# A change to a kernel

A Trainium2 kernel in raw Bass. Each change is traced through the code before it is run; then its result is given, and at the end why.

## The inputs

From the reference program:

~~~python
D_MODEL = 1024
BATCH = 1
SEQ = 128
DEPTH = 2
DEC_BATCH = 1
DEC_SEQ = 512
PAST_LEN = 128
GRID_W = 64
N_EVEN = (DEPTH + 1) // 2
N_ODD = DEPTH // 2
EPS = 1e-6
MIX_W = D_MODEL
FNET_W = MIX_W // 2
FNET_GROUPS = 4
FNET_GW = FNET_W // FNET_GROUPS
CONV_W = MIX_W // 2
CONV_HEADS = 8
SHORT_CONV_K = 3
EVEN_IN = FNET_W + 3 * CONV_W
SSM_INNER = 2 * D_MODEL
SSM_HEADDIM = 64
SSM_HEADS = SSM_INNER // SSM_HEADDIM
SSM_GROUPS = 8
SSM_STATE = 128
SSM_CONV_K = 3
SSM_CHUNK = 128
SSM_CONV_DIM = SSM_INNER + 2 * SSM_GROUPS * SSM_STATE
SSM_IN = SSM_INNER + SSM_CONV_DIM + 2 * SSM_HEADS
PEER_HEADS = 8
PEER_NKEYS = 128
PEER_EXPERTS = PEER_NKEYS * PEER_NKEYS
PEER_TOPK = 16
PEER_DKEY = 256
PEER_BLOCK = 128
kernel_name = "hybrid_fnet_shortconv_ssd_peer_diffusion_step"
~~~

The reference program's inputs, by name, type and shape:

~~~text
x_prompt: float32 [1, 128, 1024]
x_sample: float32 [1, 512, 1024]
c: float32 [1, 1024]
state_ssd_fwd: float32 [1, 1, 32, 64, 128]
state_ssd_bwd: float32 [1, 1, 32, 64, 128]
c_ctx: float32 [1024]
adaln_w: float32 [2, 1024, 6144]
adaln_b: float32 [2, 6144]
norm_mix: float32 [2, 1024]
norm_ffn: float32 [2, 1024]
norm_final: float32 [1024]
even_w_in: float32 [1, 1024, 2048]
even_conv_w: float32 [1, 3, 512]
even_w_out: float32 [1, 1024, 1024]
ssd_w_in: float32 [1, 1024, 6208]
ssd_conv_w: float32 [1, 3, 4096]
ssd_conv_b: float32 [1, 4096]
ssd_dt_bias: float32 [1, 2, 32]
ssd_a_log: float32 [1, 2, 32]
ssd_d: float32 [1, 32]
ssd_norm_w: float32 [1, 2048]
ssd_w_out: float32 [1, 2048, 1024]
peer_w_q: float32 [2, 1024, 2048]
peer_keys: float32 [2, 8, 2, 128, 128]
peer_u: float32 [2, 16384, 1024]
peer_v: float32 [2, 16384, 1024]
~~~

## The kernel

This version passes the check below. Parts that the changes do not touch are left out, as marked.

~~~python
import concourse.bass as bass
from concourse import mybir
from contextlib import ExitStack, contextmanager
# ... lines 4 to 9 stand in the diff
P = 128
D_MODEL = 1024
NCH = D_MODEL // P
SAMPLE, PROMPT = 512, 128
TOK = SAMPLE + PROMPT
TILES = TOK // P
HALF_TOK = TOK // 2
HALVES = (slice(0, HALF_TOK), slice(HALF_TOK, TOK))
# ... lines 18 to 20 left out
SAMPLE_TILES = SAMPLE // P
DEPTH = 2
GRID_W = 64
EPS = 1e-6
MODS = 6
EVEN_IN = 2048
GROUPS = 4
SSM_INNER = 2048
# ... lines 29 to 33 left out
PEER_HEADS = 8
TOPK = 16
ENTRIES = PEER_HEADS * TOPK
KEYS = 128
EXPERT_BLOCKS = 128
DENSE = 448
SPARSE = TOK - DENSE
HALF = P // 2
SPARSE_AT = (SAMPLE, SAMPLE - P)
SPARSE_TILES = len(SPARSE_AT)
DENSE_PARTS = ((SAMPLE - P, HALF), (0, P), (P, P), (2 * P, P))
UNITS = ENTRIES + ENTRIES // 2
# ... lines 46 to 54 stand in the diff
SH1, SC1, G1, SH2, SC2, G2 = range(MODS)
N_ADALN = MODS * NCH
N_FIRST = 2 * NCH
N_EVEN_IN = EVEN_IN // P
N_EVEN_OUT = NCH
N_WQ = 2048 // P
EARLY_OF = (14, 14, 14, 14, 16)
EXP_AT = 11
EARLY = sum(EARLY_OF)
# ... lines 64 to 85 left out
    def __init__(self, sem):
        self.sem, self.base, self.k = sem, 0, 0
    def did(self, ins):
        self.k += 1
        return ins.then_inc(self.sem, 1)
# ... lines 91 to 100 left out
def bcast(ap, axis, n):
    v = ap.unsqueeze(axis)
    shape = list(v.shape)
# ... lines 104 to 116 stand in the diff
    def gates(self, a, b):
        parts = []
        if a < ENTRIES:
            parts.append((a, min(b, ENTRIES), self.all_gates[:, 0, a:min(b, ENTRIES)]))
        if b > ENTRIES:
# ... lines 122 to 127 stand in the diff
        d = [("dot", u) for u in range(dots, dots + n_dots)]
# ... lines 129 to 133 left out
def hybrid_trunk(nc, stream, keys, wdt, xin, cols_d, rows_d, masks_d, dft_d, state_in, cond_rows, ada_rows, u0, u1, v0, v1, norm_w_rows, y_out, state_out,
# ... lines 135 to 142 stand in the diff
            return ctx.enter_context(nc.semaphore(name))
        xT = sb("xT", [P, NCH, TOK])
# ... lines 145 to 150 left out
        scale_ffn = [sb(f"scale_ffn{layer}", [P, NCH, 2]) for layer in range(DEPTH)]
# ... lines 152 to 155 left out
        def row(name):
            at, n = ROW_AT[name]
            return rows[:, at:at + n]
# ... lines 159 to 162 left out
        dve_steps = Steps(sem("dve_steps"))
# ... lines 164 to 191 left out
        x_parked, x_back = sem("x_parked"), sem("x_back")
        def norm_modulate(tag, dst, scale, shift):
            with ExitStack() as ph:
# ... lines 195 to 201 left out
                with nc.Block() as block:
# ... lines 203 to 228 left out
                    def _(dve):
# ... lines 230 to 232 left out
                        for c in range(NCH):
                            nc.vector.tensor_tensor(dst[:, c, :], xT[:, c, :], rms[:, :], ALU.mult).then_inc(scaled, 1)
        front_sems = [sem("front_" + n) for n in ("hi_cast", "split")]
# ... lines 236 to 243 stand in the diff
                fronts_done[0] += 1
                self.before, self.rooted_before = calls * NCH, calls * 2
                self.cast_before, self.split_before = fronts * len(self.ACT_CASTS), fronts * NCH
                if by_token is not None:
# ... lines 248 to 254 stand in the diff
                    if c >= 2:
                        act.wait_ge(summed, self.before + c - 1)
                    nc.scalar.activation(self.sq[:, c % 2, :], xT[:, c, :], ACT.Square).then_inc(squared, 1)
            def sums(self, pe):
# ... lines 259 to 285 left out
            def keep_flips(self, act):
                flipped = norm_sems[5]
                for h in range(2):
                    act.wait_ge(flipped, self.flipped_before + 2 * (h + 1))
                    for t in range(SPARSE_TILES):
                        rows_ = slice(0, P) if t == 0 else slice(HALF, P)
# ... lines 292 to 297 stand in the diff
                dve_steps.did(nc.vector.reciprocal(self.rms[:, :], self.rms[:, :]))
                dve_steps.settle(dve)
            def scale_chunk(self, c):
                nc.vector.tensor_tensor(self.whole[:, c, :], xT[:, c, :], self.rms[:, :], ALU.mult).then_inc(norm_sems[3], 1)
            def split_chunk(self, dve, c):
                modulated, (hi_cast, split) = norm_sems[4], front_sems
# ... lines 304 to 349 left out
            def __init__(self, into):
                self.first = take(N_FIRST)
                self.scond = sb("scond", [P, NCH, 2], into=into)
                self.ps = [pb(f"psada{k}", into=into) for k in range(4)]
                self.silu_done, self.biased = sem("ada_silu_done"), sem("ada_biased")
                self.scale_ready = sem("ada_scale_ready")
# ... lines 356 to 385 left out
        PAIRS_IN = 2
# ... lines 387 to 393 stand in the diff
                opening = FirstAdaln(ph) if adaln else None
                first = take(n_blocks)
                wide = sb(f"wide{tag}", [P, 2, 2, 1024], F32R, into=ph)
                widths = [part.stop - part.start for _, part in moving]
                ps = [[pb(f"ps{tag}{j}{h}", into=ph) for h in range(2)] for j in range(2)]
                pair_free, wide_used, hi_done = (sem(f"{n}_{tag}") for n in ("pair_free", "wide_used", "hi_done"))
# ... lines 400 to 418 stand in the diff
                    def _(sp):
                        if opening is not None:
# ... lines 421 to 429 left out
                        def load_pair(p):
                            if p >= PAIRS_IN:
                                sp.wait_ge(ada_dotted, dots_before + 4 * (p - PAIRS_IN + 1))
                            sp.dma_start(rows_in[:, p % PAIRS_IN, :, :],
                                         ada_rows[begin_row + 2 * p:begin_row + 2 * p + 2].rearrange("b p n -> p b n"))\
                              .then_inc(pair_in[p % PAIRS_IN], 16)
                        sp.dma_start(crow[:, :, :], cond_rows).then_inc(cond_in, 16)
                        pairs = n_side // 2
                        ahead = min(PAIRS_IN, pairs)
# ... lines 439 to 445 stand in the diff
                                sp.wait_ge(blocks_used, first + s + 1)
                                load_half(sp, s // HALF_RING % 2, first + SLOTS + s + 1 - HALF_RING)
# ... lines 448 to 451 left out
                    def _(act):
# ... lines 453 to 456 left out
                        def hi(i, s):
                            loaded(act, s, i + first // SLOTS)
                            act.wait_ge(wide_used, i * SLOTS + (s + 1))
                            nc.scalar.activation(wide[:, s % 2, 0, :], ring[:, s, :], ACT.Copy).then_inc(hi_done, 1)
# ... lines 461 to 469 left out
                        for n in range(n_blocks):
                            hi(n // SLOTS, n % SLOTS)
                            if front is not None and n == 1:
                                if opening is None:
                                    front.roots(act)
                                if opening is not None:
                                    act.wait_ge(opening.scale_ready, 1)
# ... lines 477 to 482 stand in the diff
                    @block.gpsimd
# ... lines 484 to 525 left out
                    def _(dve):
                        dve.sem_inc(pair_free, 2)
                        if front is not None:
                            front.reciprocal(dve)
                            if opening is not None:
# ... lines 531 to 533 left out
                                for c in range(NCH):
                                    front.split_chunk(dve, c)
                            else:
# ... lines 537 to 543 stand in the diff
                                    if e >= 2:
                                        dve.wait_ge(ada_dotted, dots_before + 2 * (e - 1))
                                    for k, out in ((0, junk[:, e % 2, :]), (1, at_)):
# ... lines 547 to 553 stand in the diff
                            nc.vector.tensor_tensor(to, to, bias, ALU.add).then_inc(ada_biased, 1)
# ... lines 555 to 563 left out
        def copy_halves(dst, halves=HALVES):
            def f(m, ps):
                for part, bank in zip(halves, ps):
                    last = nc.vector.tensor_copy(dst[:, bass.ds(m, 1), part].rearrange("p a t -> p (a t)"),
                                                 bank[:, 0:part.stop - part.start])
                return last
            return f
# ... lines 571 to 708 left out
        def peer_sem(name):
            if name not in peer_sems:
                peer_sems[name] = sem("peer_" + name)
            return peer_sems[name]
        peer_sems = {}
        def peer_sem(name):
            if name not in peer_sems:
                peer_sems[name] = sem("peer_" + name)
            return peer_sems[name]
# ... lines 718 to 725 left out
        def begun_at(count, steps):
            at_ = [[] for _ in range(steps)]
            for k in range(count):
                at_[k * steps // count].append(k)
            return at_
        def peer(layer):
            tag = f"_p{layer}"
            if layer > 0:
                with nc.Block() as block:
                    @block.sync
                    def _(sp):
                        for s in peer_sems.values():
# ... lines 738 to 781 stand in the diff
            gelu = sb(f"gelu_early{tag}", [P, 2, DENSE], into=ph)
            ps = [pb(f"pk{tag}{j}", into=ph) for j in range(3)]
# ... lines 784 to 795 stand in the diff
            DOTS_PER_TILE = len(rows_in.jobs) // (TILES - 1)
            TILE_OF = [at_ // P for at_ in SPARSE_AT] + [at_ // P for at_, _ in DENSE_PARTS[1:]]
# ... lines 798 to 800 left out
            fetched_at = dict(enumerate(begun_at(DOTS_PER_TILE, min(EARLY_OF) - 1), start=1))
# ... lines 802 to 808 stand in the diff
                          .then_inc(stored[e % 2], 16)
                    with sp.Fori(0, EARLY // SLOTS) as r:
                        for k in range(2):
                            for e in range(2):
                                store(r, k * HALF_RING + e)
                            sp.wait_ge(blocks_used, r * SLOTS + (first + (k + 1) * HALF_RING))
# ... lines 815 to 825 left out
                def _(pool):
                    for e in range(EARLY):
# ... lines 828 to 830 left out
                        for n in range(1, TILES):
                            for j in fetched_at.get(e - BEGIN[n], ()):
                                if n == 1 and j == 0:
                                    pool.wait_ge(ids_ready, 1)
# ... lines 835 to 841 stand in the diff
                            pe.wait_ge(turned_out, d)
                        for k in range(3):
                            last = nc.tensor.transpose(pt[:, k * P:(k + 1) * P], found[:, k, :], masks[:, IDENT, :])
                        last.then_inc(turned, 1)
                    def activate(n, count):
                        with pe.Fori(0, count // 2) as r:
                            for j in range(2):
# ... lines 849 to 853 left out
                                                         c == 0, c == NCH - 1)
# ... lines 855 to 861 stand in the diff
                                pe.wait_ge(scores_copied, 4 * n + 1)
# ... lines 863 to 874 left out
                def _(act):
# ... lines 876 to 878 left out
                    def hi(e):
                        if e % HALF_RING == 0:
                            act.wait_ge(half_loaded[e // HALF_RING % 2], ((first + e) // SLOTS + 1) * 16)
# ... lines 882 to 891 stand in the diff
                            act.wait_ge(scores_done, n * 4 + (b + 1))
                            nc.scalar.activation(sc[:, 4 * b:4 * b + 4, :].rearrange("p h k -> p (h k)"), ps[b % 3][:, :],
                                                 ACT.Copy).then_inc(scores_copied, 1)
                    def exponents(n):
                        act.wait_ge(exp_in, n + 1)
                        nc.scalar.activation(found[:, 2, :], found[:, 2, :], ACT.Exp).then_inc(exp_out, 1)
                    def keep(d):
                        act.wait_ge(turned, d + 2)
                        at_, width = DENSE_PARTS[d]
# ... lines 901 to 915 left out
                def _(dve):
                    v = nc.vector
                    def best8(ins_of, n):
                        dve_steps.settle(dve)
                        dve.sem_inc(batches_begun, 1)
                        for j in range(n):
# ... lines 922 to 927 stand in the diff
                        def dots(count=1):
# ... lines 929 to 931 left out
                        dve.wait_ge(scores_copied, n * 4 + 4)
# ... lines 933 to 974 left out
                        def lookup(dst, steps_of):
                            dve_steps.settle(dve)
                            dve_steps.did(v.tensor_tensor(
                                prod[:, :, :].rearrange("p (h r) m -> p h r m", h=H),
                                passed[:, :, :].rearrange("p (h r) m -> p h r m", h=H), steps_of, ALU.mult))
                            dve_steps.settle(dve)
                            dve_steps.did(v.tensor_reduce(dst, prod[:, :, :], AX.X, ALU.add))
# ... lines 982 to 988 stand in the diff
                        dots(2)
# ... lines 990 to 1014 left out
            def __init__(self, layer, stage, slots):
                self.layer, self.jobs, self.slots = layer, STAGE_JOBS[stage], slots
                self.first = sum(len(STAGE_JOBS[n]) for n in range(stage))
                self.target = []
                for k in range(len(self.jobs)):
                    landed_count[k % len(slots)] += 1
                    self.target.append(16 * landed_count[k % len(slots)])
# ... lines 1022 to 1044 left out
        def gelu_units(act, units, a, b, n, jobs_done, gelued):
            act.wait_ge(jobs_done, JOB_NUMBER["dot", b - 1] + 1)
            nc.scalar.activation(units.raw[:, a:b], units.raw[:, a:b], ACT.Gelu).then_inc(gelued, 1)
        def weigh_units(dve, units, a, b, n, gelued, weighted):
# ... lines 1049 to 1055 stand in the diff
            PER_STEP = DENSE // STEPS
# ... lines 1057 to 1063 stand in the diff
                own_rows = sb(f"rows_late{tag}", [P, LATE_SLOTS, D_MODEL], into=ph)
                rows_in = StageRows(layer, 1, lent_rows() + [own_rows[:, j, :] for j in range(LATE_SLOTS)])
                jobs_at = begun_at(len(rows_in.jobs), STEPS)
# ... lines 1067 to 1069 left out
                (his_done, h_done, gelu_done, hots_ready, hots_gated, g_done, g_copied) = (
                    peer_sem("late_" + n) for n in ("his_done", "h_done", "gelu_done", "hots_ready", "hots_gated", "g_done", "g_copied"))
# ... lines 1072 to 1077 stand in the diff
                        for m in range(STEPS):
                            sp.wait_ge(gelu_done, m + 3)
                            sp.dma_start(hidden_dram[EARLY + m], gelu[:, m % 2, :]).then_inc(stored[m % 2], 16)
                            if m % HALF_RING == 1:
# ... lines 1082 to 1094 stand in the diff
                            rows_in.fetch(pool, units, k, jobs_done)
                    @block.tensor
# ... lines 1097 to 1116 left out
                    def _(act):
                        act.sem_inc(gelu_done, 2)
                        def hi(m):
                            if m % HALF_RING == 0:
                                act.wait_ge(half_loaded[m // HALF_RING % 2], ((first + m) // SLOTS + 1) * 16)
                            nc.scalar.activation(wide[:, m % 2, 0, :], ring[:, m % SLOTS, :], ACT.Copy).then_inc(his_done, 1)
# ... lines 1123 to 1133 left out
                        for m in range(STEPS):
# ... lines 1135 to 1142 left out
                            w, at_ = divmod(m, STEPS_PER_PIECE)
                            if at_ == 0 and w >= 2:
                                act.wait_ge(piece_stored[w % 2], w // 2 * 16)
# ... lines 1146 to 1152 stand in the diff
                    def _(dve):
# ... lines 1154 to 1171 left out
                        for m in range(STEPS):
                            if m + 1 < STEPS:
                                hots(m + 1)
                            if m + 2 < STEPS:
# ... lines 1176 to 1182 stand in the diff
            GROUP = HALF_RING
# ... lines 1184 to 1195 stand in the diff
                outs = [pb(f"ov{tag}{d}", into=ph) for d in range(NCH)]
                by_piece = lambda ap: ap.rearrange("p (w t) -> p w t", t=PIECE)
                (whi_done, mul_done, ahi_done, alo_done, v_done, drained, first_half, turned) = (
                    peer_sem("v_" + n) for n in ("whi_done", "mul_done", "ahi_done", "alo_done", "v_done", "drained",
                                                 "first_half", "turned"))
                jobs_done, gelued, weighted = (peer_sem("unit_" + n) for n in ("jobs_done", "gelued", "weighted"))
                units.accs[1] = sb(f"acc1{tag}", [P, D_MODEL], into=ph)
                factors_in = [peer_sem(f"v_factors_in{j}") for j in range(2)]
# ... lines 1204 to 1228 stand in the diff
                    def _(pe):
                        def step(b, s, start, stop):
                            pe.wait_ge(blocks_used, b + (first + 1))
                            pe.wait_ge(alo_done, b + 1)
# ... lines 1233 to 1253 left out
                    def _(act):
                        def weights_hi(b):
                            if b % HALF_RING == 0:
                                act.wait_ge(half_loaded[b // HALF_RING % 2], ((first + b) // SLOTS + 1) * 16)
                            if b >= 4:
                                act.wait_ge(v_done, b - 3)
# ... lines 1260 to 1266 stand in the diff
                            if b == WEIGH_AT:
# ... lines 1268 to 1272 left out
                    def _(dve):
# ... lines 1274 to 1278 left out
                        def gate(b):
# ... lines 1280 to 1290 stand in the diff
                        for b in range(-3, N):
# ... lines 1292 to 1322 left out
        def ssd_mixer():
            with ExitStack() as ph:
                Y = sb("Y", [P, TILES, SSM_INNER], into=ph)
                squares = sb("squares", [P, TILES, 4], into=ph)
                with ExitStack() as h_life:
# ... lines 1328 to 1330 left out
                    gate_by_z(Y, hT, squares)
# ... lines 1332 to 1338 stand in the diff
                W64 = 2 * HEADS
# ... lines 1340 to 1568 left out
                        act.sem_inc(S["turned_out"], 2)
# ... lines 1570 to 1767 left out
                        def hi(r, s):
                            act.wait_ge(half_loaded[s // HALF_RING], (r + (first // SLOTS + 1)) * 16)
                            act.wait_ge(wide_used, r * SLOTS + (s + 1))
                            nc.scalar.activation(wide[:, s % 2, 0, :], ring[:, s, :], ACT.Copy).then_inc(his_done, 1)
# ... lines 1772 to 1855 left out
        def scale_of(t):
            return lambda c, k: t[:, c, k:k + 1]
        def shift_of(comp, layer):
            return lambda c, k: mods_of[layer][:, comp * NCH + c, k:k + 1]
        stages = []
        for layer in range(DEPTH):
# ... lines 1862 to 1875 left out
def kernel(**inputs):
# ... lines 1877 to 1902 left out
    keys = a["peer_keys"].transpose(0, 4, 1, 2, 3).reshape(DEPTH, P, 2 * PEER_HEADS * KEYS)
# ... lines 1904 to 1914 left out
        np.arange(TOPK, dtype=f32), np.array(PAIR_AT, f32), np.array([0] + PAIRS_OF[:-1], f32)])
# ... lines 1916 to 1933 left out
    arrays = {n: np.ascontiguousarray(v) for n, v in arrays.items()}
# ... lines 1935 to 1941 stand in the diff
    r = run_bass_kernel_spmd(nc, [{f"in_{n}": v for n, v in arrays.items()}], core_ids=[0]).results[0]
# ... lines 1943 to 1946 left out
~~~

## The check

Each version is built for the chip and then run in the instruction-level simulator with its race detector on. The run must end, and the outputs must be finite and agree with the reference within bounds. A version can fail by a data race, a semaphore race, a deadlock, NaN or inf, wrong values, a read of memory that it has not written, or a refusal by the build. The simulator fills memory that was never written with NaN and refuses most reads of bytes that still belong to an earlier tile.

## Change 1, to the kernel above

~~~diff
--- before.py
+++ after.py
@@ -4,6 +4,7 @@
 F32 = mybir.dt.float32
 F32R = mybir.dt.float32r
 U32 = mybir.dt.uint32
+BF16 = mybir.dt.bfloat16
 ALU = mybir.AluOpType
 ACT = mybir.ActivationFunctionType
 AX = mybir.AxisListType
@@ -46,9 +47,10 @@
 DOTS_BY_STAGE = (64, 64, 64)
 ADDS_BY_STAGE = (0, 60, 132)
 LENT_SLOTS = TOK * NCH // D_MODEL
-LATE_SLOTS, V_SLOTS = 6, 12
+LATE_SLOTS, V_SLOTS = 4, 10
 PIECE = 32
 PIECES = DENSE // PIECE
+STORED_PIECES = PIECES - 1
 SLOTS = 8
 HALF_RING = SLOTS // 2
 NEG = -3.0e38
@@ -104,13 +106,17 @@
     shape[axis] = n
     return v.broadcast_to(shape)
 class Units:
-    def __init__(self, by_token, ids, sgate, half_ids, half_gate, acc, raw, weight):
+    def __init__(self, by_token, in_psum, ids, sgate, half_ids, half_gate, raw, weight):
+        self.in_psum = in_psum
         self.by_token, self.all_ids, self.all_gates = by_token, ids, sgate
-        self.half_ids, self.half_gate, self.accs = half_ids, half_gate, [acc, None]
+        self.half_ids, self.half_gate, self.accs = half_ids, half_gate, [None, None]
         self.raw, self.weight = raw, weight
     def ids(self, u):
         return self.all_ids[:, 0, u:u + 1] if u < ENTRIES else self.half_ids[:, u - ENTRIES:u - ENTRIES + 1]
     def tokens(self, u):
+        if self.in_psum is not None:
+            assert u < ENTRIES
+            return self.in_psum[:, :]
         return self.by_token[:, u // ENTRIES, :]
     def acc(self, u):
         return self.accs[u // ENTRIES][:, :]
@@ -122,6 +128,9 @@
             a = max(a, ENTRIES)
             parts.append((a, b, self.half_gate[:, a - ENTRIES:b - ENTRIES]))
         return parts
+class Factors:
+    def __init__(self, kept, gates0, hidden0):
+        self.kept, self.gates, self.hidden = kept, [gates0, None], [hidden0, None]
 def unit_jobs():
     dots, adds, stages = 0, 0, []
     for n, (n_dots, n_adds) in enumerate(zip(DOTS_BY_STAGE, ADDS_BY_STAGE)):
@@ -135,8 +144,8 @@
                  gates_dram, hidden_dram, x_park):
     ctx = ExitStack()
     with ctx:
-        def sb(name, shape, dt=F32, into=ctx):
-            return into.enter_context(nc.sbuf_tensor(name, shape, dt))
+        def sb(name, shape, dt=F32, into=ctx, side="left"):
+            return into.enter_context(nc.sbuf_tensor(name, shape, dt, side=side))
         def pb(name, cols=512, into=ctx):
             return into.enter_context(nc.psum_tensor(name, [P, cols], F32))
         def sem(name, into=ctx):
@@ -236,8 +245,9 @@
         fronts_done = [0]
         class NormFront:
             ACT_CASTS = (0, 1, 2, 4, 5, 6)
-            def __init__(self, temps, h2, scale, shift, by_token=None):
-                self.temps, self.h2, self.scale, self.shift, self.by_token = temps, h2, scale, shift, by_token
+            def __init__(self, temps, h2, scale, shift, by_token=None, in_psum=None, dense_copies=()):
+                self.in_psum, self.dense_copies = in_psum, dense_copies
+                self.h2, self.scale, self.shift, self.by_token = h2, scale, shift, by_token
                 self.sq, self.rms, self.whole = temps[:, 0:2, :], temps[:, 2, :], temps[:, NCH:2 * NCH, :]
                 calls, fronts = norms_done[0], fronts_done[0]
                 norms_done[0] += 1
@@ -248,7 +258,9 @@
                     self.flipped_before = flips_done[0]
                     flips_done[0] += 2 * SPARSE_TILES
             def on_banks(self, sums, flips):
-                self.sum_s, self.sum_p, self.flip = sums[0], sums[1], flips
+                self.sum_s, self.sum_p = sums
+                if flips is not None:
+                    self.flip = [[self.in_psum[:, h * 512:(h + 1) * 512] for h in range(2)], flips]
             def squares(self, act):
                 squared, summed = norm_sems[0:2]
                 for c in range(NCH):
@@ -292,6 +304,11 @@
                         last = nc.scalar.activation(self.by_token[rows_, t, h * 512:(h + 1) * 512], self.flip[t][h][rows_, :],
                                                     ACT.Copy)
                 last.then_inc(halves_turned, 1)
+            def copy_dense(self, act):
+                act.wait_ge(front_sems[1], self.split_before + NCH)
+                for part in range(2):
+                    for to, from_ in self.dense_copies:
+                        nc.scalar.activation(to[:, :, part, :], from_[:, :, part, :].bitcast(F32), ACT.Copy)
             def reciprocal(self, dve):
                 rooted = norm_sems[2]
                 dve.wait_ge(rooted, self.rooted_before + 2)
@@ -387,7 +404,7 @@
         side_sems = [sem("ada_" + n) for n in ("cond_in", "cond_silu", "dotted", "side_biased")] + \
                     [sem(f"ada_pair_in{j}") for j in range(PAIRS_IN)]
         side_done = [0, 0]
-        def project_split(tag, n_blocks, moving, evacuate, chunks=NCH, side=None, front=None, adaln=False):
+        def project_split(tag, n_blocks, moving, evacuate, chunks=NCH, side=None, side_in=None, front=None, adaln=False):
             each = chunks // NCH
             per_round = SLOTS // each
             with ExitStack() as ph:
@@ -400,19 +417,19 @@
                 if front is not None:
                     flips = None
                     if front.by_token is not None:
-                        flips = [[pb(f"flip{tag}{t}{h}", into=ph) for h in range(2)] for t in range(SPARSE_TILES)]
+                        flips = [pb(f"flip{tag}{h}", into=ph)[:, :] for h in range(2)]
                     front.on_banks(ps[1], flips)
                 if side is not None:
                     layer, lo, hi = side
                     n_side = hi - lo
-                    crow = sb(f"crow{tag}", [P, 2, D_MODEL], into=ph)
-                    rows_in = sb(f"ada_in{tag}", [P, PAIRS_IN, 2, D_MODEL], into=ph)
-                    junk = sb(f"ada_junk{tag}", [P, 2, D_MODEL], into=ph)
+                    if side_in is None:
+                        side_in = sb(f"ada_in{tag}", [P, 2 + PAIRS_IN, 2, D_MODEL], into=ph)
+                    crow, junk, rows_in = side_in[:, 0, :, :], side_in[:, 1, :, :], side_in[:, 2:2 + PAIRS_IN, :, :]
                     cond_in, cond_silu, ada_dotted, ada_biased, *pair_in = side_sems
                     uses, rows_before = side_done
                     side_done[:] = uses + 1, rows_before + n_side
                     dots_before, rounds_before = 2 * rows_before, rows_before // (2 * PAIRS_IN)
-                    per = n_side // n_blocks
+                    per = n_side * each // n_blocks
                     begin_row = lo - N_FIRST if layer == 0 else N_ADALN - N_FIRST + lo
                 with nc.Block() as block:
                     @block.sync
@@ -439,7 +456,7 @@
                         for p in range(ahead):
                             load_pair(p)
                         for s in range(n_blocks):
-                            while ahead < pairs and 2 * (ahead - PAIRS_IN + 1) <= per * (s + 1):
+                            while ahead < pairs and 2 * (ahead - PAIRS_IN + 1) <= per * ((s + 1) // each):
                                 load_pair(ahead)
                                 ahead += 1
                             if s % HALF_RING == HALF_RING - 1 and first + SLOTS + s < N_BLOCKS:
@@ -477,6 +494,7 @@
                                 front.modulate(act)
                                 if front.by_token is not None:
                                     front.keep_flips(act)
+                                    front.copy_dense(act)
                             if side is not None and n == 1:
                                 act.wait_ge(cond_in, 16 * (uses + 1))
                                 nc.scalar.activation(crow[:, :, :], crow[:, :, :], ACT.Silu).then_inc(cond_silu, 1)
@@ -537,7 +555,7 @@
                                 front.scale_and_split(dve, 2)
                         if side is not None:
                             dve.wait_ge(cond_silu, uses + 1)
-                            for o in range(n_blocks):
+                            for o in range(n_blocks // each):
                                 for e in range(o * per, (o + 1) * per):
                                     p, at_ = e // 2, rows_in[:, e // 2 % PAIRS_IN, e % 2, :]
                                     dve.wait_ge(pair_in[p % PAIRS_IN], (rounds_before + p // PAIRS_IN + 1) * 16)
@@ -547,7 +565,7 @@
                                         nc.vector.tensor_tensor_reduce(
                                             out=out, in0=at_, in1=crow[:, k, :], scale=1.0, scalar=0.0, op0=ALU.mult, op1=ALU.add,
                                             accum_out=mods_of[layer][:, lo + e, k:k + 1]).then_inc(ada_dotted, 1)
-                                dve.wait_ge(wide_used, o + 3)
+                                dve.wait_ge(wide_used, (o + 1) * each + 2)
                                 evacuate(o, ps[o % 2]).then_inc(pair_free, 1)
                             dve.wait_ge(ada_dotted, dots_before + 2 * n_side)
                             to, bias = adaln_bias(layer, lo, hi)
@@ -738,44 +756,50 @@
                             sp.sem_clear(s)
             with ExitStack() as sparse_life:
                 by_token = sb(f"by_token{tag}", [P, SPARSE_TILES, D_MODEL], into=sparse_life)
-                ids = sb(f"ids{tag}", [P, SPARSE_TILES, ENTRIES], U32, into=sparse_life)
-                sgate = sb(f"sgate{tag}", [P, SPARSE_TILES, ENTRIES], into=sparse_life)
-                half_ids = sb(f"half_ids{tag}", [P, ENTRIES // 2], U32, into=sparse_life)
-                half_gate = sb(f"half_gate{tag}", [P, ENTRIES // 2], into=sparse_life)
-                acc = sb(f"acc{tag}", [P, D_MODEL], into=sparse_life)
-                raw, weight = (sb(f"{n}{tag}", [P, UNITS], into=sparse_life) for n in ("raw", "weight"))
-                units = Units(by_token, ids, sgate, half_ids, half_gate, acc, raw, weight)
                 with ExitStack() as h_life:
                     h2 = sb(f"h2{tag}", [P, NCH, 2, DENSE], F32R, into=h_life)
                     idT = sb(f"idT{tag}", [P, 3, DENSE], into=h_life)
                     with ExitStack() as ph:
                         qT = sb(f"qT{tag}", [P, N_WQ, TOK], into=ph)
-                        ranges = (slice(0, DENSE), slice(DENSE, TOK))
+                        in_psum = pb(f"tokens{tag}", D_MODEL, into=ph)
                         with ExitStack() as s_life:
-                            h2s = sb(f"h2s{tag}", [P, NCH, 2, SPARSE], F32R, into=s_life)
-                            front = NormFront(qT, list(zip((h2, h2s), ranges)), scale_of(scale_ffn[layer]), shift_of(SH2, layer),
-                                              by_token)
-                            project_split(f"q{layer}", N_WQ, [(h2, slice(0, DENSE)), (h2s, slice(0, SPARSE))],
-                                          copy_halves(qT, ranges), side=(1, N_FIRST, N_ADALN) if layer == 0 else None, front=front)
+                            h2s = sb(f"h2s{tag}", [P, NCH, 2, HALF_TOK], F32R, into=s_life)
+                            front = NormFront(qT, list(zip((h2[:, :, :, HALVES[0]], h2s), HALVES)), scale_of(scale_ffn[layer]),
+                                              shift_of(SH2, layer), by_token, in_psum,
+                                              [(h2[:, :, :, HALF_TOK:DENSE], h2s[:, :, :, 0:DENSE - HALF_TOK])])
+                            project_split(f"q{layer}", N_WQ, [(half, HALVES[0]) for half in (h2, h2s)], copy_halves(qT),
+                                          side=(1, N_FIRST, 2 * N_FIRST) if layer == 0 else None, front=front)
+                        lasting = lambda name, shape, dt=F32: sb(f"{name}{tag}", shape, dt, into=sparse_life, side="right")
+                        ids, sgate = lasting("ids", [P, SPARSE_TILES, ENTRIES], U32), lasting("sgate", [P, SPARSE_TILES, ENTRIES])
+                        half_ids, half_gate = lasting("half_ids", [P, ENTRIES // 2], U32), lasting("half_gate", [P, ENTRIES // 2])
+                        raw, weight = lasting("raw", [P, UNITS]), lasting("weight", [P, UNITS])
+                        units = Units(by_token, in_psum, ids, sgate, half_ids, half_gate, raw, weight)
                         keysT = sb(f"keysT{tag}", [P, 2 * PEER_HEADS * KEYS], into=ph)
                         top_keys(layer, tag, ph, h2, qT, keysT, idT, units)
-                    scatter_gates(layer, tag, h2, idT, units)
-                values(layer, tag, units)
+                    units.in_psum = None
+                    units.accs[0] = lasting("acc", [P, D_MODEL])
+                    factors = Factors(*(
+                        lasting(n, shape)
+                        for n, shape in (("kept", [P, KEYS, PIECE]), ("gbuf0", [P, STORED_PIECES, HALF_RING, PIECE]),
+                                         ("hidden_in0", [P, HALF_RING, DENSE]))))
+                    scatter_gates(layer, tag, h2, idT, units, factors)
+                values(layer, tag, units, factors)
         def top_keys(layer, tag, ph, h2, qT, keysT, idT, units):
             first = take(EARLY)
             H2 = 2 * PEER_HEADS
             sc = sb(f"sc{tag}", [P, H2, KEYS], into=ph)
             best = sb(f"best{tag}", [P, H2, TOPK], into=ph)
             besti = sb(f"besti{tag}", [P, H2, TOPK], U32, into=ph)
-            idstep = sb(f"idstep{tag}", [P, H2, TOPK], into=ph)
+            idstep = sb(f"idstep{tag}", [P, H2, TOPK], BF16, into=ph)
+            before16 = sb(f"before16{tag}", [P, TOPK], BF16, into=ph)
             cand = sb(f"cand{tag}", [P, PEER_HEADS, PAIRS], into=ph)
             bestf = cand[:, :, :].rearrange("p h k -> p (h k)")[:, 0:H2 * TOPK].rearrange("p (h k) -> p h k", h=H2)
             top = sb(f"top{tag}", [P, PEER_HEADS, TOPK], into=ph)
             posi = sb(f"posi{tag}", [P, PEER_HEADS, TOPK], U32, into=ph)
             posf = sb(f"posf{tag}", [P, ENTRIES], into=ph)
             start_of = sb(f"start_of{tag}", [P, ENTRIES], into=ph)
-            passed = sb(f"passed{tag}", [P, ENTRIES, TOPK], into=ph)
-            prod = sb(f"prod{tag}", [P, ENTRIES, TOPK], into=ph)
+            passed = sb(f"passed{tag}", [P, ENTRIES, TOPK], BF16, into=ph)
+            prod = sb(f"prod{tag}", [P, ENTRIES, TOPK], BF16, into=ph)
             found = sb(f"found{tag}", [P, 3, ENTRIES], into=ph)
             total = sb(f"total{tag}", [P, PEER_HEADS], into=ph)
             wide = sb(f"wide_early{tag}", [P, 2, 2, 1024], F32R, into=ph)
@@ -784,12 +808,14 @@
             hs = [pb(f"he{tag}{j}", into=ph) for j in range(2)]
             pt = pb(f"pt{tag}", into=ph)
             batches_begun = peer_sem("batches_begun")
-            (keys_loaded, scores_done, scores_copied, sc_free, exp_in, exp_out, found_ready, turned, turned_out) = (
-                peer_sem("top_" + n) for n in ("keys_loaded", "scores_done", "scores_copied", "sc_free", "exp_in",
+            (scores_done, scores_copied, sc_free, exp_in, exp_out, found_ready, turned, turned_out) = (
+                peer_sem("top_" + n) for n in ("scores_done", "scores_copied", "sc_free", "exp_in",
                                            "exp_out", "found_ready", "turned", "turned_out"))
             his_done, h_done, gelu_done, ids_ready, half_in = (
                 peer_sem("early_" + n) for n in ("his_done", "h_done", "gelu_done", "ids_ready", "half_in"))
             stored = [peer_sem(f"early_stored{j}") for j in range(2)]
+            KEY_PARTS = 4
+            keys_loaded = [peer_sem(f"top_keys_loaded{b}") for b in range(KEY_PARTS)]
             ids, sgate = units.all_ids, units.all_gates
             rows_in = StageRows(layer, 0, lent_rows())
             jobs_done = peer_sem("unit_jobs_done")
@@ -802,7 +828,9 @@
             with nc.Block() as block:
                 @block.sync
                 def _(sp):
-                    sp.dma_start(keysT[:, :], keys[layer]).then_inc(keys_loaded, 16)
+                    for b in range(KEY_PARTS):
+                        part = slice(b * 4 * KEYS, (b + 1) * 4 * KEYS)
+                        sp.dma_start(keysT[:, part], keys[layer][:, part]).then_inc(keys_loaded[b], 16)
                     def store(r, e):
                         sp.wait_ge(gelu_done, r * SLOTS + (e + 3))
                         sp.dma_start(hidden_dram[bass.ds(r * SLOTS + e, 1)].rearrange("a p t -> p (a t)"), gelu[:, e % 2, :])\
@@ -835,7 +863,6 @@
                                 rows_in.fetch(pool, units, (n - 1) * DOTS_PER_TILE + j, jobs_done)
                 @block.tensor
                 def _(pe):
-                    pe.wait_ge(keys_loaded, 16)
                     def turn(d):
                         pe.wait_ge(found_ready, d + 1)
                         if d >= 1:
@@ -855,7 +882,9 @@
                                 last.then_inc(h_done, 1)
                     for n in range(TILES):
                         t = TILE_OF[n]
-                        for b in range(4):
+                        for b in range(KEY_PARTS):
+                            if n == 0:
+                                pe.wait_ge(keys_loaded[b], 16)
                             if n and b < 3:
                                 pe.wait_ge(scores_copied, 4 * n if b == 0 else 4 * (n - 1) + b + 1)
                             if b == 3:
@@ -882,10 +911,10 @@
                         nc.scalar.activation(wide[:, e % 2, 0, :], ring[:, e % SLOTS, :], ACT.Copy).then_inc(his_done, 1)
                     def activate(e):
                         act.wait_ge(h_done, e + 1)
+                        if e + 2 < EARLY:
+                            hi(e + 2)
                         act.wait_ge(stored[e % 2], (e // 2 + 1) * 16)
                         nc.scalar.activation(gelu[:, e % 2, :], hs[e % 2][:, 0:DENSE], ACT.Gelu).then_inc(gelu_done, 1)
-                        if e + 2 < EARLY:
-                            hi(e + 2)
                     def copy_scores(n):
                         act.wait_ge(sc_free, n + 1)
                         for b in range(4):
@@ -922,6 +951,7 @@
                             dve_steps.did(ins_of(j))
                     dve.sem_inc(sc_free, 1)
                     dve.sem_inc(turned, 1)
+                    dve_steps.did(v.tensor_copy(before16[:, :], row("pairs_before")))
                     H = PEER_HEADS
                     def tile_steps(n, d, sparse):
                         begun = [0]
@@ -982,7 +1012,7 @@
                         dve_steps.settle(dve)
                         dve_steps.did(v.tensor_tensor(passed[:, :, :], bcast(posf[:, :], 2, TOPK), ranks(row("pair_at")), ALU.is_ge))
                         dots()
-                        lookup(start_of[:, :], bcast(bcast(row("pairs_before"), 1, TOPK), 1, H))
+                        lookup(start_of[:, :], bcast(bcast(before16[:, :], 1, TOPK), 1, H))
                         dots(2)
                         iz = idstep[:, :, :].rearrange("p (h z) k -> p h z k", z=2)
                         lookup(found[:, 0, :], bcast(iz[:, :, 0, :], 2, TOPK))
@@ -1049,7 +1079,13 @@
             dve.wait_ge(gelued, n + 1)
             for begin, end, gates in units.gates(a, b):
                 nc.vector.tensor_tensor(units.weight[:, begin:end], units.raw[:, begin:end], gates, ALU.mult).then_inc(weighted, 1)
-        def scatter_gates(layer, tag, h2, idT, units):
+        def load_factors(sp, factors, g, factors_in):
+            j, at_ = g % 2, g * HALF_RING
+            sp.dma_start(factors.gates[j][:, :, :, :].rearrange("p w b t -> p w (b t)"),
+                         gates_dram[:, :, at_:at_ + HALF_RING, :].rearrange("w p b t -> p w (b t)")).then_inc(factors_in[j], 16)
+            sp.dma_start(factors.hidden[j][:, :, :], hidden_dram[at_:at_ + HALF_RING].rearrange("b p t -> p b t"))\
+              .then_inc(factors_in[j], 16)
+        def scatter_gates(layer, tag, h2, idT, units, factors):
             first = take(LATE)
             EACH = 4
             STEPS = LATE
@@ -1057,7 +1093,7 @@
             GROUPS_ = PER_STEP // EACH
             STEPS_PER_PIECE = PIECE // PER_STEP
             with ExitStack() as ph:
-                staged = sb(f"staged{tag}", [P, 2, KEYS, PIECE], into=ph)
+                staged = [sb(f"staged{tag}", [P, KEYS, PIECE], into=ph), factors.kept]
                 hot = sb(f"hot{tag}", [P, 2, 2, PER_STEP, KEYS], into=ph)
                 wide = sb(f"wide_late{tag}", [P, 2, 2, 1024], F32R, into=ph)
                 gelu = sb(f"gelu_late{tag}", [P, 2, DENSE], into=ph)
@@ -1072,6 +1108,8 @@
                 jobs_done, gelued, weighted = (peer_sem("unit_" + n) for n in ("jobs_done", "gelued", "weighted"))
                 stored = [peer_sem(f"late_stored{j}") for j in range(2)]
                 piece_stored = [peer_sem(f"piece_stored{j}") for j in range(2)]
+                factors_in = [peer_sem(f"v_factors_in{j}") for j in range(2)]
+                FIRST_FACTORS_AT = STEPS - 2
                 with nc.Block() as block:
                     @block.sync
                     def _(sp):
@@ -1082,13 +1120,16 @@
                                 q = m // HALF_RING
                                 sp.wait_ge(blocks_used, first + (q + 1) * HALF_RING)
                                 load_half(sp, q % 2, first + SLOTS + q * HALF_RING)
-                            if m % STEPS_PER_PIECE == STEPS_PER_PIECE - 1:
-                                w = m // STEPS_PER_PIECE
+                            w = m // STEPS_PER_PIECE
+                            if m % STEPS_PER_PIECE == STEPS_PER_PIECE - 1 and w < STORED_PIECES:
                                 sp.wait_ge(g_copied, 2 * GROUPS_ + GROUPS_ * (m + 1))
-                                sp.dma_start(gates_dram[w], staged[:, w % 2, :, :]).then_inc(piece_stored[w % 2], 16)
+                                sp.dma_start(gates_dram[w], staged[w % 2][:, :, :]).then_inc(piece_stored[w % 2], 16)
+                            if m == FIRST_FACTORS_AT:
+                                for j in range(2):
+                                    sp.wait_ge(piece_stored[j], 16 * ((STORED_PIECES + 1 - j) // 2))
+                                load_factors(sp, factors, 0, factors_in)
                         for j in range(2):
                             sp.wait_ge(stored[j], 16 * STEPS // 2)
-                            sp.wait_ge(piece_stored[j], 16 * PIECES // 2)
                     @block.gpsimd
                     def _(pool):
                         for k in range(len(rows_in.jobs)):
@@ -1146,7 +1187,7 @@
                             for g in range(GROUPS_):
                                 act.wait_ge(g_done, GROUPS_ * m + g + 1)
                                 token = at_ * PER_STEP + g * EACH
-                                nc.scalar.activation(staged[:, w % 2, :, token:token + EACH],
+                                nc.scalar.activation(staged[w % 2][:, :, token:token + EACH],
                                                      pg[m % 2][g][:, :].rearrange("p (t i) -> p i t", t=EACH),
                                                      ACT.Copy).then_inc(g_copied, 1)
                     @block.vector
@@ -1176,7 +1217,7 @@
                                 lo(m + 2)
                             for k in jobs_at[m]:
                                 rows_in.work(dve, units, k, jobs_done)
-        def values(layer, tag, units):
+        def values(layer, tag, units, factors):
             first = take(EXPERT_BLOCKS)
             mods = mods_of[layer]
             N = EXPERT_BLOCKS
@@ -1184,12 +1225,14 @@
             with ExitStack() as ph:
                 wide = sb(f"wide_v{tag}", [P, 4, 2, 1024], F32R, into=ph)
                 acts = sb(f"acts{tag}", [P, 4, 2, DENSE], F32R, into=ph)
-                hidden = sb(f"hidden_in{tag}", [P, 2, GROUP, DENSE], into=ph)
-                gbuf = sb(f"gbuf{tag}", [P, 2, PIECES, GROUP, PIECE], into=ph)
+                factors.hidden[1] = sb(f"hidden_in1{tag}", [P, GROUP, DENSE], into=ph)
+                factors.gates[1] = sb(f"gbuf1{tag}", [P, STORED_PIECES, GROUP, PIECE], into=ph)
+                hidden, kept_from = factors.hidden, STORED_PIECES * PIECE
                 own_rows = sb(f"rows_v{tag}", [P, V_SLOTS, D_MODEL], into=ph)
                 rows_in = StageRows(layer, 2, [own_rows[:, j, :] for j in range(V_SLOTS)])
-                jobs_at = begun_at(len(rows_in.jobs), N)
+                jobs_at = [[] for _ in range(GROUP)] + begun_at(len(rows_in.jobs), N - GROUP)
                 DOTTED = DOTS_BY_STAGE[0], DOTS_BY_STAGE[0] + DOTS_BY_STAGE[1], UNITS
+                X_BACK_AT = N // GROUP // 2
                 LAST_DOT = rows_in.jobs.index(("dot", UNITS - 1))
                 WEIGH_AT = 1 + min(b for b in range(N) if LAST_DOT in jobs_at[b])
                 assert rows_in.jobs.index(("add", DOTTED[1])) >= jobs_at[WEIGH_AT + 1][0]
@@ -1204,25 +1247,19 @@
                 with nc.Block() as block:
                     @block.sync
                     def _(sp):
-                        def load_factors(g):
-                            j, at_ = g % 2, g * GROUP
-                            if g >= 2:
-                                sp.wait_ge(alo_done, (g - 1) * GROUP)
-                            sp.dma_start(gbuf[:, j, :, :, :].rearrange("p w b t -> p w (b t)"),
-                                         gates_dram[:, :, at_:at_ + GROUP, :].rearrange("w p b t -> p w (b t)"))\
-                              .then_inc(factors_in[j], 16)
-                            sp.dma_start(hidden[:, j, :, :], hidden_dram[at_:at_ + GROUP].rearrange("b p t -> p b t"))\
-                              .then_inc(factors_in[j], 16)
-                        sp.dma_start(xT[:, :, :], x_park).then_inc(x_back, 16)
-                        load_factors(0)
                         for g in range(N // GROUP):
                             if g + 1 < N // GROUP:
-                                load_factors(g + 1)
+                                if g >= 1:
+                                    sp.wait_ge(alo_done, g * GROUP)
+                                load_factors(sp, factors, g + 1, factors_in)
+                            if g == X_BACK_AT:
+                                sp.dma_start(xT[:, :, :], x_park).then_inc(x_back, 16)
                             if first + SLOTS + g * GROUP < N_BLOCKS:
                                 sp.wait_ge(blocks_used, first + (g + 1) * GROUP)
                                 load_half(sp, g % 2, first + SLOTS + g * GROUP)
                     @block.gpsimd
                     def _(pool):
+                        pool.wait_ge(factors_in[1], 32)
                         for k in range(len(rows_in.jobs)):
                             rows_in.fetch(pool, units, k, jobs_done)
                     @block.tensor
@@ -1260,7 +1297,7 @@
                             nc.scalar.activation(wide[:, b % 4, 0, :], ring[:, b % SLOTS, :], ACT.Copy).then_inc(whi_done, 1)
                         def acts_hi(b):
                             act.wait_ge(mul_done, b + 1)
-                            nc.scalar.activation(acts[:, b % 4, 0, :], hidden[:, b // GROUP % 2, b % GROUP, :],
+                            nc.scalar.activation(acts[:, b % 4, 0, :], hidden[b // GROUP % 2][:, b % GROUP, :],
                                                  ACT.Copy).then_inc(ahi_done, 1)
                         gelu_units(act, units, DOTTED[0], DOTTED[1], 1, jobs_done, gelued)
                         for b in range(-3, N):
@@ -1280,11 +1317,12 @@
                             j, e = b // GROUP % 2, b % GROUP
                             if e == 0:
                                 dve.wait_ge(factors_in[j], (b // (2 * GROUP) + 1) * 32)
-                            a = by_piece(hidden[:, j, e, :])
-                            v.tensor_tensor(a, a, gbuf[:, j, :, e, :], ALU.mult).then_inc(mul_done, 1)
+                            a, last = by_piece(hidden[j][:, e, 0:kept_from]), hidden[j][:, e, kept_from:DENSE]
+                            v.tensor_tensor(a, a, factors.gates[j][:, :, e, :], ALU.mult)
+                            v.tensor_tensor(last, last, factors.kept[:, b, :], ALU.mult).then_inc(mul_done, 1)
                         def acts_lo(b):
                             dve.wait_ge(ahi_done, b + 1)
-                            v.tensor_tensor(acts[:, b % 4, 1, :], hidden[:, b // GROUP % 2, b % GROUP, :],
+                            v.tensor_tensor(acts[:, b % 4, 1, :], hidden[b // GROUP % 2][:, b % GROUP, :],
                                             acts[:, b % 4, 0, :].bitcast(F32), ALU.subtract).then_inc(alo_done, 1)
                         weigh_units(dve, units, DOTTED[0], DOTTED[1], 1, gelued, weighted)
                         dve.wait_ge(weighted, 2)
@@ -1332,7 +1370,8 @@
                 y2 = sb("y2_ssd", [P, SSM_INNER // P, 2, TOK], F32R, into=ph)
                 norm_y(Y, squares, y2)
                 project_split("ssd_out", N_SSD_OUT, [(y2, part) for part in HALVES], add_gated_halves(G1, 1),
-                              chunks=2 * NCH)
+                              chunks=2 * NCH, side=(1, 2 * N_FIRST, N_ADALN),
+                              side_in=Y[:, 0:2 + PAIRS_IN, :].rearrange("p t (a n) -> p t a n", a=2))
         def ssd_scan(Y, hT):
             first = take(N_SSD)
             with ExitStack() as ph:
@@ -1935,7 +1974,7 @@
     aps = [nc.dram_tensor(f"in_{n}", v.shape, F32, kind="ExternalInput").ap() for n, v in arrays.items()]
     y = nc.dram_tensor("y", (P, NCH, TOK), F32, kind="ExternalOutput").ap()
     state_out = nc.dram_tensor("state_out", (SSM_GROUPS, P, 2, GW), F32, kind="ExternalOutput").ap()
-    gates = nc.dram_tensor("gates", (PIECES, P, KEYS, PIECE), F32, kind="Internal").ap()
+    gates = nc.dram_tensor("gates", (STORED_PIECES, P, KEYS, PIECE), F32, kind="Internal").ap()
     hidden = nc.dram_tensor("hidden", (EXPERT_BLOCKS, P, DENSE), F32, kind="Internal").ap()
     x_park = nc.dram_tensor("x_park", (P, NCH, TOK), F32, kind="Internal").ap()
     hybrid_trunk(nc, *aps, y, state_out, gates, hidden, x_park)
~~~

### Trace

1. Hunks in order.
 - BF16; LATE_SLOTS 6→4, V_SLOTS 12→10; STORED_PIECES = 13.
 - `Units`: `in_psum`, `accs` starts as `[None, None]`. New `Factors`. `sb` gains `side`.
 - `NormFront`: flips of tile 0 go to `in_psum`; new `copy_dense` on ScalarE; `self.temps` dropped.
 - `project_split`: two flip banks, one `side_in` tensor, `each` in the side loop.
 - `peer`: `h2s` widened to 320, side rows 16..31, right-side tiles.
 - `top_keys`: bf16 `idstep`, `passed`, `prod`, `before16`; keys in four DMAs on four semaphores; `hi(e + 2)` earlier.
 - `scatter_gates`: piece 13 stays in `factors.kept`; factor group 0 loaded at m = 54.
 - `values`: split buffers, two multiplies, jobs from b = 4, a Pool wait, xT reload at g = 16.
 - `ssd_out`: side rows 32..47 in Y; gates DRAM has 13 pieces.

2. SBUF space, known tiles in bytes per partition. xT 20480 and ring 32768 give 53248 throughout.
 - q projection before: h2 28672, idT 5376, qT 40960, h2s 12288, wide 16384, side tiles 32768, by_token 8192, other sparse tiles 8192 (2048 + 512 + 4096 + 1536): 206080. After: h2s grows by 8192 and those 8192 come later: 206080 again.
 - `values` after: wide 32768, acts 14336, hidden 14336, gates 13312, rows 40960, acc1 4096, kept 16384, sparse tiles 16384, plus 53248: 205824, under the peak that already fits.
 - `scatter_gates` after: staged and kept 32768, hot 16384, wide 16384, gelu 3584, rows 16384, h2 28672, idT 5376, sparse 16384, gbuf0 6656, hidden0 7168, plus 53248: 203008.
 - `top_keys` shrinks. Unprinted persistent tiles are common to all phases. Space closes; right-side tiles die with `sparse_life`.

3. PSUM. In the q projection: ps 4 banks, `in_psum` [P, 1024] 2 banks, flips 2: 8. In `top_keys`: `in_psum` 2, ps 3, hs 2, pt 1: 8. Each flip (t, h) still has its own bank, so keeping one half while the other is written shares no bank.

4. Dots from PSUM. Stage 0 has 64 dots, so `assert u < ENTRIES` holds and tile 0 alone is needed; its flip covers all partitions and both 512-column halves. Only VectorE touches those banks in `top_keys`. A dot pairs a fetched SBUF row with one PSUM tensor; the Trainium skill's PSUM page permits at most one tensor input from PSUM. `units.in_psum = None` precedes stage 1, which uses `by_token`. Stage 0 has no adds, so a None accumulator is not reached through an add; `accs[0]` is set before `scatter_gates`. Where the accumulator is initialised is left out.

5. `copy_dense`. h2 receives tokens 0..319, h2s 320..639; tokens 320..447 are copied from `h2s[..., 0:128]` to `h2[..., 320:448]`. Does it read a finished split? It waits for `split_before + NCH`, one increment per chunk, and a low part follows the cast high part. Could this wait cycle? `front.modulate(act)` precedes it on ScalarE, and VectorE splits before its side work. PE meanwhile reads only `h2[..., 0:320]`. The next reader of the copied bytes is PE in the following block; ScalarE runs later `hi` casts that are counted and is FIFO. Output F32R from a bitcast F32 is the form `acts_lo` reads. Closed.

6. Evacuation: both moving parts are `HALVES[0]` wide, so widths are 320 and 320, matching `copy_halves(qT)` with its default HALVES. Closed.

7. Side work, layer 0: 16 rows over 16 blocks, per = 1. In `ssd_out`, assuming 16 blocks as 8 outputs of two blocks, each = 2, per = 16·2//16 = 2, eight outer trips, rows 0..15. VectorE waits `wide_used` 4 at o = 0 and 18 at o = 7; these are blocks 2 and 16 after the initial 2. Sync at s = 1 loads pair 2 after 4 dots, which are o = 0's rows and precede its evacuation. At s = 11 it loads pair 7 after 24 dots, thus o = 5's dots, which need blocks 0..9; the halves loaded at s = 3 and s = 7 already cover up to 15. No cycle.
 - `rows_before` stays a multiple of 4, so the rounds are exact.
 - G1 and SH2 of layer 1 are rows 16..31, ready before `ssd_out`; SC2 and G2 are 32..47, ready before layer 1's peer. Does the first part form `scale_ffn[1]` from unwritten SC2? Those lines are left out; nothing printed shows it.
 - Y [P, 5, 2048] sliced to [P, 4, 2, 1024] is scratch only after `norm_y` has read it.

8. bf16 lookup. `passed` is 0 or 1; `prod` holds one step. Pair counts and key differences lie within ±127 or so and are exact in bf16. The reduction writes `start_of` or `found`, both fp32, so no accumulation has a low-precision output. `before16` is written through `dve_steps.did` and `lookup` settles first. The lines writing `idstep` are left out; its source `bestf` remains fp32. Closed for the printed lines.

9. Keys. Part b is columns 512b..512b+511, four score heads. PE waits `keys_loaded[b]` 16 before part b at n = 0. Each DMA has its own semaphore, and each is a `peer_sem`, so layer 1 clears it.

10. `hi(e + 2)` before the store wait. It follows `h_done` e + 1, so wide slot e % 2 is free. At e = 6, hi(8) needs the half loaded after stores 0 and 1; at e = 10, hi(12) needs stores 4 and 5. Neither needs gelu(e). Did PE rely on the old order to reuse `hs[e % 2]`? Its wait lines are left out. `store` waiting for e + 3 shows `gelu_done` starts at 2, the usual credit for two banks, so a wait on `gelu_done` by PE is likely. Not proved.

11. Pieces. STEPS = 56, PER_STEP = 8, four steps per piece. Piece 13 uses `staged[1]`, which is kept, after `piece_stored[1]` reaches 6·16 for pieces 1..11. Piece 12 is stored at m = 51. At m = 54 sync waits 7·16 and 6·16, exactly the counts of 7 even and 6 odd pieces, then reads DRAM. Hidden blocks 0..3 were stored in `top_keys`. ScalarE finishes piece 13 inside this block.

12. Factor ring in `values`. g = 0 loads group 1 at once; g = 1 waits `alo_done` 4 and loads group 2 over group 0; g = 30 waits 120 and loads 31 over 29. Group 0's 32 increments come from scatter; VectorE awaits 32 before use. Pool's wait for 32 on `factors_in[1]` needs both first DMAs; the next increments follow `alo_done` 8, after VectorE saw 32. Closed.

13. Multiplies: columns 0..415 by 13 pieces and 416..447 by `kept[:, b, :]`, with KEYS as the block index. They are disjoint and VectorE is FIFO, so the increment on the second covers both.

14. Jobs: 196 over 124 steps. With dots and adds alternating, the last dot is at 126: step 79, b = 83, WEIGH_AT 84; `jobs_at[85]` starts at 129, and add 128 is at 132. The assertion holds on that reckoning.

15. xT returns at g = 16, after stage 1 has stopped lending its slots; stage 2 uses only own rows. The printed VectorE lines before the loop do not wait on `x_back`.

16. The riskiest new access is ScalarE's earlier weight cast, because PE's bank wait is unseen; the credit of 2 in `gelu_done` points to an explicit wait. The split of layer 1's adaLN rows is the next open place. No fault follows from the printed lines; the forecast is a pass.

Verdict before the run: it passes the check (chance of passing: 79 in 100).

### Result

The version passed the check. It also gave the right result on a Trainium2 chip.

## Why change 1 passed

A near version failed with a data race:

~~~text
RaceCondition: Single-core race (core 0)
READ(h2s_p0) without proper synchronization with prior op WRITE(h2s_p0) which is DVE instruction #341, but this READ is only synchronized with DVE instructions through #339.
Prior Instruction I-3385 : DVE TensorCopy out=[dt.float32r@h2s_p0_set+4480:[[5120, 128], [1, 320]]] in=[dt.float32@qT_p0_set+9920:[[10240, 128], [1, 320]]]  update:S[dve_steps]++1
Current Instruction I-2409 : ACT Activation out=[dt.float32r@h2_p0_set+320:[[7168, 128], [896, 8], [1, 128]]] in=[dt.float32@h2s_p0_set:[[5120, 128], [640, 8], [1, 128]], 0, 1, 0] func=ActivationFunctionType.Copy 
~~~

From that version to this one:

~~~diff
--- before.py
+++ after.py
@@ -306,4 +306,5 @@
                 last.then_inc(halves_turned, 1)
             def copy_dense(self, act):
+                act.wait_ge(front_sems[1], self.split_before + NCH)
                 for part in range(2):
                     for to, from_ in self.dense_copies:
~~~

`copy_dense` adds a ScalarE read of `h2s`, and VectorE writes part of what it reads. `ACT_CASTS = (0, 1, 2, 4, 5, 6)` omits chunks 3 and 7, so VectorE casts the high parts of those two.

The near version's message names such a pair. I-3385, DVE instruction #341, is a TensorCopy writing `h2s_p0` at 4480 = 7·640: the high part of chunk 7, from `whole` chunk 7 at 15·640 + 320 = 9920 in qT. I-2409 is ScalarE's Copy of eight chunks, 128 tokens each, into `h2_p0` at 320. Its order reached only DVE #339.

The one differing line is `act.wait_ge(front_sems[1], self.split_before + NCH)`. `front_sems[1]` is `split`, and `split_before` grows by NCH = 8 per front, so the wait asks for all eight chunks. Chunk 7's split needs its high part and likely follows #341 on VectorE; the body of `split_chunk` is left out. The same wait covers the low parts, which the loop copies with `part` = 1.

The deciding rule is the message's: a read on one engine must be synchronized with the prior write on another. The overview page also calls unsynced concurrent access a real hazard. This version passed on the chip; the near version on a chip: not run.

The trace in hindsight. The forecast was right. Step 5 decided it: it asked whether `copy_dense` reads a finished split, closed that on the wait for `split_before + NCH`, and checked for a cycle. It did not say that VectorE casts the high part of chunk 7, which is the write the near run reports.

Step 16 ranked the earlier `hi(e + 2)` as riskiest; no shown run breaks there. Steps 7, 8, 10 and 14 rested partly on left-out lines: the block count of `ssd_out` and the use of SC2, the writers of `idstep`, PE's wait before reusing `hs`, and the job order. The pass settles that these break nothing in the runs made.

To carry over. When one engine gains a copy of a tile whose chunks are cast by two engines, list which engine writes each chunk and part, and check that the copy waits on a count reached only after the last write of both engines.
